# A change to a kernel

A Trainium2 kernel in Tile for eight cores. Each change is traced through the code before it is run; then its result is given, and at the end why.

## The inputs

From the reference program:

~~~python
D_MODEL = 1024
BATCH = 1
SEQ = 1024
DEPTH = 2
CTX_LEN = 256
GRID_W = 64
BLOCK = 128
WINDOW = 128
RET_HEADS = 4
RET_DK = 128
RET_DV = 128
RET_W = RET_HEADS * RET_DV
HEAD_DIM = 64
WIN_Q_HEADS = 8
WIN_KV_HEADS = 2
AX_Q_HEADS = 8
AX_KV_HEADS = 2
WIN_W = WIN_Q_HEADS * HEAD_DIM
AX_W = AX_Q_HEADS * HEAD_DIM
ROPE_BASE = 10000.0
EPS = 1e-6
NEG = -1e30
IN_SIZES = (RET_HEADS * RET_DK, RET_HEADS * RET_DK, RET_W, RET_W,
            WIN_W, WIN_KV_HEADS * HEAD_DIM, WIN_KV_HEADS * HEAD_DIM, WIN_W,
            AX_W, AX_KV_HEADS * HEAD_DIM, AX_KV_HEADS * HEAD_DIM, AX_W,
            3 * D_MODEL)
IN_W = sum(IN_SIZES)
kernel_name = 'hybrid_retention_window_axial_dit_block'
_drawn_inputs = setup_float32
def setup_float32(seed: int = 0) -> dict:
    key = jax.random.key(0)
    ks = jax.random.split(key, 20)
    f32 = jnp.float32
    nrm = lambda k, shp: jax.random.normal(k, shp, f32)
    base_decay = 1.0 - 2.0 ** (-5.0 - jnp.arange(RET_HEADS, dtype=f32))
    base_logit = jnp.log(base_decay / (1.0 - base_decay))
    return {
        'x': nrm(ks[0], (BATCH, SEQ, D_MODEL)),
        'c': nrm(ks[1], (BATCH, D_MODEL)),
        'ctx': nrm(ks[2], (BATCH, CTX_LEN, D_MODEL)),
        'c_ctx': nrm(ks[3], (D_MODEL,)),
        'norm_w': 1.0 + 0.02 * nrm(ks[4], (DEPTH, D_MODEL)),
        'w_mod': nrm(ks[5], (DEPTH, D_MODEL, 3 * D_MODEL)) * (0.5 * D_MODEL ** -0.5),
        'b_mod': 0.01 * nrm(ks[6], (DEPTH, 3 * D_MODEL)),
        'w_in': nrm(ks[7], (DEPTH, D_MODEL, IN_W)) * D_MODEL ** -0.5,
        'ret_decay_fwd': base_logit[None] + 0.05 * nrm(ks[8], (DEPTH, RET_HEADS)),
        'ret_decay_bwd': base_logit[None] + 0.05 * nrm(ks[9], (DEPTH, RET_HEADS)),
        'win_sink': 0.5 * nrm(ks[10], (DEPTH, WIN_Q_HEADS)),
        'ax_q_gain': 1.0 + 0.02 * nrm(ks[11], (DEPTH, HEAD_DIM)),
        'ax_k_gain': 1.0 + 0.02 * nrm(ks[12], (DEPTH, HEAD_DIM)),
        'w_proj_ret': nrm(ks[13], (DEPTH, RET_W, D_MODEL)) * RET_W ** -0.5,
        'w_proj_win': nrm(ks[14], (DEPTH, WIN_W, D_MODEL)) * WIN_W ** -0.5,
        'w_proj_ax': nrm(ks[15], (DEPTH, AX_W, D_MODEL)) * AX_W ** -0.5,
        'w_out': nrm(ks[16], (DEPTH, D_MODEL, D_MODEL)) * D_MODEL ** -0.5,
        'final_norm_w': 1.0 + 0.02 * nrm(ks[17], (D_MODEL,)),
    }
def setup_float32(seed=0):
    import zlib
    import numpy as np
    out = dict(_drawn_inputs(seed))
    spreads = {}
    factors = {'norm_w': 8.0,
     'b_mod': 6.82,
     'win_sink': 8.0,
     'ax_q_gain': 8.0,
     'ax_k_gain': 8.0,
     'final_norm_w': 2.876}
    for name, (base, spread) in spreads.items():
        noise = np.random.default_rng([zlib.crc32(name.encode()), seed]).standard_normal(out[name].shape)
        drawn = base * np.exp(spread * noise) if base else spread * noise
        out[name] = __import__('jax').numpy.asarray(drawn.astype(out[name].dtype))
    for name, factor in factors.items():
        out[name] = (out[name] * factor).astype(out[name].dtype)
    return out
def setup_inputs():
    return {k: jnp.asarray(v).astype(jnp.bfloat16) for k, v in setup_float32(0).items()}
~~~

## The kernel

This version passes the check below. Parts that the changes do not touch are left out, as marked.

~~~python
import numpy as np
import ml_dtypes
from concourse import bass, mybir
F32 = mybir.dt.float32
BF = mybir.dt.bfloat16
FH = mybir.dt.float16
AF = mybir.ActivationFunctionType
OP = mybir.AluOpType
AX = mybir.AxisListType
ALL8 = ("core_a", "core_b", "hbm")
EPS = 1e-6
GROUPS = [list(range(8))]
C_RQ, C_RK, C_RV, C_RG = 0, 512, 1024, 1536
C_WQ, C_WK, C_WG = 2048, 2560, 2816
C_AQ, C_AK, C_AG = 3328, 3840, 4096
C_MG = 4608
def input_shard_spec():
    return {
        "x": (None, ALL8, None),
        "ctx": (None, ALL8, None),
        "w_mod": (None, None, ALL8),
    }
# ... lines 23 to 81 left out
    def words(a, dt):
        return np.ascontiguousarray(a.astype(dt)).view(f32)
# ... lines 84 to 89 left out
def kernel(tc, ins, outs):
# ... lines 91 to 100 left out
    with ExitStack() as es:
        cp = es.enter_context(tc.sbuf_pool(name="const", bufs=1))
        wp = es.enter_context(tc.sbuf_pool(name="wts", bufs=7))
        wk = es.enter_context(tc.sbuf_pool(name="work", bufs=1))
        pp = es.enter_context(tc.psum_pool(name="pp", bufs=4))
        ps = es.enter_context(tc.psum_pool(name="ps", bufs=2))
        cur = [None]
        def stage(name):
            if cur[0] is not None:
                cur[0].__exit__(None, None, None)
            cur[0] = nc.named_scope(name) if name else None
            if name:
                cur[0].__enter__()
        def ct(shape, dt, name, tag=None):
            return cp.tile(shape, dt, name=name, tag=tag or name)
        def f32t(name):
            return wk.tile([128, 512], F32, name=name, tag="F", bufs=6)
        def fht(name, dt=FH):
            return wk.tile([128, 512], dt, name=name, tag="H", bufs=6)
        def wt(shape, dt, name, bufs=1, tag=None):
            return wk.tile(shape, dt, name=name, tag=tag or name, bufs=bufs)
        def ppt(dt=F32, name="ppt"):
            return pp.tile([128, 512 if dt == F32 else 1024], dt, name=name, tag="pp")
        def s2t(name="s2"):
            return ps.tile([128, 2, 512], F32, name=name, tag="s2")
        def tt(eng, out, a, b, op):
            return eng.tensor_tensor(out, a, b, op)
        stage("loads")
        xc_tok = wp.tile([128, 8, 512], BF, name="xc_tok", tag="w")
# ... lines 130 to 132 left out
        packc = ct([16, 128], BF, "packc")
        identb = ct([128, 128], BF, "identb")
        wmod = [wp.tile([128, 8, 512], BF, name="wmod0", tag="w"), None]
        act.dma_start(out=packc[0:8, :], in_=ins["c"].rearrange("a (r p) -> (a r) p", p=128))
        nc.sync.dma_start(out=identb[:], in_=d_ident[:, :])
        act.dma_start(out=packc[8:16, :], in_=ins["c_ctx"].rearrange("(r p) -> r p", p=128))
        nc.sync.dma_start(out=x_tok, in_=ins["x"][0])
        act.dma_start(out=c_tok, in_=ins["ctx"][0])
        nc.sync.dma_start(out=wmod[0][:, :, 0:384], in_=ins["w_mod"][0].rearrange("(k p) n -> p k n", p=128))
        act.preload_act_table_set("exp_and_others")
        act.dma_start(out=pack[0:48, :], in_=ins["b_mod"].rearrange("l (r p) -> (l r) p", p=128))
        act.dma_start(out=pack[48:64, :], in_=ins["norm_w"].rearrange("l (r p) -> (l r) p", p=128))
        act.dma_start(out=pack[64:66, :].rearrange("l (u d) -> l u d", u=2), in_=ins["ax_q_gain"][:, :].unsqueeze(1).to_broadcast([2, 2, 64]))
        act.dma_start(out=pack[66:68, :].rearrange("l (u d) -> l u d", u=2), in_=ins["ax_k_gain"][:, :].unsqueeze(1).to_broadcast([2, 2, 64]))
        def wchunk(parts, name):
            w = wp.tile([128, 8, 512], BF, name=name, tag="w")
            off = 0
            for l, a, b in parts:
                nc.sync.dma_start(
                    out=w[:, :, off:off + b - a],
                    in_=ins["w_in"][l].rearrange("(k p) n -> p k n", p=128)[:, :, a:b],
                )
                off += b - a
            return w
        w_kv0 = wchunk([(0, C_WK, C_WK + 256), (0, C_AK, C_AK + 256)], "w_kv0")
        ccore = ct([128, 900], F32, "ccore")
        cshare = ct([128, 1360], F32, "cshare")
        avec = ct([128, 16], BF, "avec")
        sinkbc = ct([128, 16], BF, "sinkbc")
        ropeh = ccore[:, 0:320].bitcast(FH).rearrange("p (a b) -> p a b", b=160)
        rope = ccore[:, 320:640].rearrange("p (a b) -> p a b", b=160)
        masks = ccore[:, 640:896].bitcast(BF).rearrange("p (a b) -> p a b", b=128)
        hot = ccore[:, 896:900]
        perm = cshare[:, 0:64].bitcast(FH)
        blk = cshare[:, 64:128].bitcast(BF)
        identh = cshare[:, 128:192].bitcast(FH)
        mask4 = cshare[:, 192:512].bitcast(BF).rearrange("p (a b) -> p a b", b=160)
        diff = cshare[:, 512:768].rearrange("p (a b) -> p a b", b=128)
        keep = cshare[:, 768:896].bitcast(FH).rearrange("p (a b) -> p a b", b=128)
        tcol = cshare[:, 896:904]
        qrow = cshare[:, 904:1224].rearrange("p (a b) -> p a b", b=160)
        hot8 = cshare[:, 1224:1232]
        ident32 = cshare[:, 1232:1360]
        ones_b = ct([128, 128], BF, "ones_b")
        dve.memset(ones_b[:], 1.0)
        blk32 = ct([128, 128], F32, "blk32")
        ones_h2 = ct([128, 128], FH, "ones_h2")
        dve.memset(ones_h2[:], 1.0)
        ones_h = ct([128, 64], FH, "ones_h")
        dve.memset(ones_h[:], 1.0)
        eps_t = ct([128, 1], F32, "eps_t")
        dve.memset(eps_t[:], EPS)
        one_t = ct([128, 1], F32, "one_t")
        dve.memset(one_t[:], 1.0)
        stage("mod0")
        es.enter_context(tc.manual_schedule(engines={mybir.EngineType.PE, mybir.EngineType.Activation}))
        up = tc.manual_schedule(engines={mybir.EngineType.DVE, mybir.EngineType.Pool})
        up.__enter__()
        pk = ppt(BF)
        pe.transpose(pk[:, 0:16], packc[:, :], identb[0:16, 0:16])
        cT = ct([128, 16], F32, "cT")
        dve.tensor_copy(cT[:], pk[:, 0:16])
        cT = cT[:]
        th = ct([128, 16], F32, "th")
        act.activation(th[:], cT, AF.Tanh, scale=0.5)
        sil = ct([128, 16], F32, "sil")
        silr = ct([128, 8, 4], FH, "silr")
        dve.scalar_tensor_tensor(silr[:, :, 0:2], th[:].rearrange("p (c k) -> p k c", c=2), 1.0, cT.rearrange("p (c k) -> p k c", c=2), OP.add, OP.mult)
        dve.scalar_tensor_tensor(sil[:], th[:], 1.0, cT, OP.add, OP.mult)
        tt(dve, silr[:, :, 2:4], sil[:].rearrange("p (c k) -> p k c", c=2), silr[:, :, 0:2], OP.subtract)
        vec = ct([128, 68], F32, "vec")
        def load_vec():
            pk = ppt(BF)
            pe.transpose(pk[:, 0:68], pack[0:68, :], identb[0:68, 0:68])
            dve.tensor_copy(vec[:], pk[:, 0:68])
        mods = []
        modg = [ct([128, 24, 2], F32, f"modg{l}") for l in range(2)]
        def do_mod_send(l):
            m = ppt()
            for t in range(3):
                for k in range(8):
                    pe.matmul(m[:, t * 4:t * 4 + 4], lhsT=wmod[l][:, k, t * 128:(t + 1) * 128], rhs=silr[:, k, :],
                              start=(k == 0), stop=(k == 7))
            ms = ct([128, 12], F32, f"mods{l}")
            act.activation(ms[:], m[:, 0:12], AF.Copy, scale=0.5)
            rb = ct([128, 8, 12], F32, f"modr{l}")
            with tc.collective(replica_groups=GROUPS, shared_outs=[rb[:]], sems=1) as cc:
                cc.remote_dma_broadcast_einops(rb[:], ms[:], remote_sem=cc.sems[0], repeat="R p f -> S p R f")
                cc.wait_inc(cc.sems[0], 16, acquire=[rb[:]])
            mods.append(ms)
            return rb
        def do_mod_fin(l, rb):
            rv = rb[:].rearrange("p r (t c) -> p (r t) c", c=4)
            tt(dve, modg[l][:], rv[:, :, 0:2], rv[:, :, 2:4], OP.add)
            tt(dve, modg[l][:], modg[l][:], vec[:, l * 24:l * 24 + 24].unsqueeze(2).to_broadcast([128, 24, 2]), OP.add)
            A = ct([128, 8, 2], F32, f"modA{l}")
            dve.scalar_tensor_tensor(A[:], modg[l][:, 8:16, :], 1.0, vec[:, 48 + 8 * l:56 + 8 * l].unsqueeze(2).to_broadcast([128, 8, 2]), OP.add, OP.mult)
            gt = ct([128, 8, 2], F32, f"modG{l}")
            dve.tensor_scalar(gt[:], modg[l][:, 16:24, :], 0.25, None, OP.mult)
            return A, modg[l][:, 0:8, :], gt
        act.preload_act_table_set("natural_log_exp_and_others")
# ... lines 234 to 266 left out
        def late_consts():
            dve.tensor_copy(av[:], avec[:])
            dve.tensor_copy(mask4c[:].rearrange("p (h q) -> p h q", h=4), mask4[:, :, 0:32])
            tt(dve, sk32[:].rearrange("p l g h -> p l (g h)"), sinkbc[:].rearrange("p (l x) -> p l x", l=2), hot8.unsqueeze(1).to_broadcast([128, 2, 8]), OP.mult)
            dve.tensor_reduce(sc32[:], sk32[:], AX.X, OP.add)
            dve.tensor_copy(sinkcol[:], sc32[:])
            dve.tensor_reduce(sink8[:], sc32[:], AX.X, OP.add)
            dve.tensor_scalar(sink8[:], sink8[:], 8.0, None, OP.mult)
            dve.tensor_scalar(sinkbc8[:], sinkbc[:], 8.0, None, OP.mult)
        fd = deque()
        def decay_tables(l):
            if l == 0:
                act.activation(lg[:], av[:], AF.Abs)
                act.activation(lg[:], lg[:], AF.Exp, scale=-1.0)
                act.activation(lg[:], lg[:], AF.Ln, bias=one_t[:])
                dve.tensor_scalar(av[:], av[:], 0.0, None, OP.min)
                tt(dve, lg[:], av[:], lg[:], OP.subtract)
            L = ct([128, 8], F32, f"L{l}")
            dve.tensor_copy(L[:].rearrange("p (d h) -> p d h", d=2), lg[:].rearrange("p (d l h) -> p d l h", d=2, l=2)[:, :, l, :])
            kd = ct([128, 2, 2, 4], F32, f"kd{l}")
            for ty in range(2):
                for d in range(2):
                    act.activation(kd[:, ty, d, :], L[:, d * 4:d * 4 + 4], AF.Exp, scale=tcol[:, ty * 2 + d:ty * 2 + d + 1])
            gam = ct([128, 2, 8], F32, f"gam{l}")
            act.activation(gam[:, 0, :], L[:], AF.Exp, scale=128.0)
            act.activation(gam[:, 1, :], L[:], AF.Exp, scale=32.0)
            gs = ct([128, 2, 2, 4], F32, f"gs{l}")
            tt(dve, gs[:].rearrange("p a b c -> p (a b) c"), gam[:].rearrange("p a (d h) -> p (a d) h", d=2),
               hot.unsqueeze(1).to_broadcast([128, 4, 4]), OP.mult)
            gsel = ct([128, 4], F32, f"gsel{l}")
            dve.tensor_reduce(gsel[:], gs[:].rearrange("p a b c -> p (a b) c"), AX.X, OP.add)
            srow = None
            if l == 0:
                sr = ppt()
                pe.matmul(sr[:, 0:2], lhsT=mask4c[:], rhs=sinkcol[:, l, :], start=True, stop=True)
                srow = ct([128, 2], F32, "srow")
                dve.tensor_scalar(srow[:], sr[:, 0:2], 8.0, None, OP.mult)
            D = ct([128, 2, 4, 128], FH, f"D{l}")
            qd = ct([128, 2, 4, 160], FH, f"qd{l}")
            for d in range(2):
                for h in range(4):
                    i = d * 4 + h
                    fd.append(lambda d=d, h=h, i=i: act.activation(qd[:, d, h, :], qrow[:, d, :], AF.Exp, scale=L[:, i:i + 1]))
            for d in range(2):
                for h in range(4):
                    i = d * 4 + h
                    fd.append(lambda d=d, h=h, i=i: act.activation(D[:, d, h, :], diff[:, d, :], AF.Exp, scale=L[:, i:i + 1]))
                fd.append(lambda d=d: tt(pool, D[:, d], D[:, d], keep[:, d].unsqueeze(1).to_broadcast([128, 4, 128]), OP.mult))
            return D, qd, kd, gsel, srow
        def regroup(t0, nt, dst, src):
            out = []
            for g in range(2):
                a, b = max(t0, 2 * g), min(t0 + nt, 2 * g + 2)
                if a >= b:
                    continue
                for odd in range(2):
                    h0 = 2 * (a - 2 * g) + odd
                    h1 = 2 * (b - 1 - 2 * g) + odd + 1
                    out.append((dst[g * 64:g * 64 + 64, h0:h1:2], src[odd * 64:odd * 64 + 64, a - t0:b - t0]))
            return out
        def scols(w, base, t):
            return w[:, :, base + t * 128:base + (t + 1) * 128]
        def proj(out, wap, hs, n0, n1):
            n = len(hs) * 8
            i = 0
            for k in range(8):
                for h in hs:
                    pe.matmul(out, lhsT=wap[:, k], rhs=h[:, k, n0:n1], start=(i == 0), stop=(i == n - 1))
                    i += 1
        def h_sq(xt, k0, nk, n, sq):
            act.activation(sq[:, k0:k0 + nk, 0:n], xt[:, k0:k0 + nk, 0:n], AF.Square)
        def h_rstd(sq, n):
            m = ppt()
            for k in range(8):
                pe.matmul(m[:, 0:n], lhsT=ones_b[:], rhs=sq[:, k, 0:n], start=(k == 0), stop=(k == 7))
            r = wt([128, 160], F32, "rst")
            act.activation(r[:, 0:n], m[:, 0:n], AF.Ln, scale=1.0 / 1024, bias=eps_t[:])
            act.activation(r[:, 0:n], r[:, 0:n], AF.Exp, scale=-0.5)
            return r
        def layer(l, xT, sqx, wts):
            first = l == 0
            Q = 160 if first else 128
            NC = 6 if first else 4
            NW = NC // 2
            fa, fb = deque(), deque()
            def fill(q, n=1):
                for _ in range(n):
                    if q:
                        q.popleft()()
                    elif q is fa and fb:
                        fb.popleft()()
            def v3(ap, b):
                return ap.rearrange("p (a b) -> p a b", b=b)
            stage(f"L{l}_h")
            if first:
                pass
            rst = h_rstd(sqx, 160)
            hh = wt([128, 8, 160], FH, "hh")
            hl = wt([128, 8, 160], FH, "hl") if first else None
            xr = v3(wt([128, 24, 160], FH, "h32", tag="tm")[:, 0:16, :].rearrange("p a b -> p (a b)").bitcast(F32), 160)
            if first:
                mod[0] = do_mod_fin(0, modrb)
            A, Bv, Gt = mod[l]
            def affine(k, cc):
                t0, t1 = ((0, 128), (128, 160))[cc]
                return xr[:, k, t0:t1], A[:, k, cc:cc + 1], Bv[:, k, cc:cc + 1], hh[:, k, t0:t1]
            for k0 in (0, 4):
                ks = slice(k0, k0 + 4)
                tt(dve, xr[:, ks], xT[:, ks], rst[:].unsqueeze(1).to_broadcast([128, 4, 160]), OP.mult)
                for k in range(k0, k0 + 4):
                    x_, a_, b_, o_ = affine(k, 1)
                    pool.tensor_scalar(o_, x_, a_, b_, OP.mult, OP.add)
                    x_, a_, b_, o_ = affine(k, 0)
                    if k % 2:
                        act.activation(o_, x_, AF.Identity, scale=a_, bias=b_)
                    else:
                        dve.tensor_scalar(o_, x_, a_, b_, OP.mult, OP.add)
            if first:
                for k0 in (0, 4):
                    ks = slice(k0, k0 + 4)
                    for k in range(k0, k0 + 4):
                        x_, a_, b_, o_ = affine(k, 0)
                        if k % 2:
                            act.activation(x_, x_, AF.Identity, scale=a_, bias=b_)
                        else:
                            dve.tensor_scalar(x_, x_, a_, b_, OP.mult, OP.add)
                        x_, a_, b_, o_ = affine(k, 1)
                        dve.tensor_scalar(x_, x_, a_, b_, OP.mult, OP.add)
                    tt(dve, hl[:, ks], xr[:, ks], hh[:, ks], OP.subtract)
                dve.tensor_copy(blk32[:], blk)
                late_consts()
            hs = [hh, hl] if first else [hh]
            def head_sq(src, m):
                sq = (f32t("hr_sqf") if first else fht("hr_sq", BF))[:, 0:m]
                act.activation(sq, src, AF.Square)
                return sq
            def head_rms(src, sq, m, gain):
                mp = ppt()
                pe.matmul(mp[:, 0:m], lhsT=(blk32[:] if first else blk), rhs=sq, start=True, stop=True)
                r = f32t("hr_r")[:, 0:m]
                act.activation(r, mp[:, 0:m], AF.Ln, bias=eps_t[:])
                act.activation(r, r, AF.Exp, scale=-0.5)
                xn = f32t("hr_x")[:, 0:m]
                dve.scalar_tensor_tensor(xn, src, gain, r, OP.mult, OP.mult)
                return xn
            def rope1(src, m):
                xh = fht("r_xh")[:, 0:m]
                act.copy(xh, src)
                xl = None
                if first:
                    xl = fht("r_xl")[:, 0:m]
                    tt(dve, xl, src, xh, OP.subtract)
                return src, xh, xl
            def rope2(pre, nt, n, dst_hi, dst_lo, t0=None):
                src, xh, xl = pre
                m = nt * n
                sp = ppt()
                pe.matmul(sp[:, 0:m], lhsT=perm, rhs=xh, start=True, stop=not first)
                if first:
                    pe.matmul(sp[:, 0:m], lhsT=perm, rhs=xl, start=False, stop=True)
                shp = [128, nt, n]
                t1, t2 = v3(f32t("r_t1")[:, 0:m], n), v3(f32t("r_t2")[:, 0:m], n)
                tt(dve, t1, v3(src, n), rope[:, 0, 0:n].unsqueeze(1).to_broadcast(shp), OP.mult)
                tt(dve, t2, v3(sp[:, 0:m], n), rope[:, 1, 0:n].unsqueeze(1).to_broadcast(shp), OP.mult)
                if t0 is None:
                    if first:
                        tt(dve, t1, t1, t2, OP.add)
                        act.copy(dst_hi, t1)
                        tt(dve, dst_lo, t1, dst_hi, OP.subtract)
                    else:
                        tt(dve, dst_hi, t1, t2, OP.add)
                    return
                yh = v3(fht("r_yh")[:, 0:m], n)
                if first:
                    yl = v3(fht("r_yl")[:, 0:m], n)
                    tt(dve, t1, t1, t2, OP.add)
                    act.copy(yh, t1)
                    tt(pool, yl, t1, yh, OP.subtract)
                    for d_, s_ in regroup(t0, nt, dst_lo, yl):
                        dve.tensor_copy(d_, s_)
                else:
                    tt(dve, yh, t1, t2, OP.add)
                for d_, s_ in regroup(t0, nt, dst_hi, yh):
                    dve.tensor_copy(d_, s_)
            def ret_units(w, n, scale, name):
                o = wt([128, 4, 160], FH, name)
                def unit(t0):
                    p_ = ppt()
                    for t in range(2):
                        proj(p_[:, t * n:(t + 1) * n], scols(w, 0, t0 + t), [hh], 0, n)
                    act.activation(o[:, t0:t0 + 2, 0:n], v3(p_[:, 0:2 * n], n), AF.Copy, scale=scale)
                fa.append(lambda: unit(0))
                fa.append(lambda: unit(2))
                return o
# ... lines 461 to 463 left out
            GQ = 3 if first else 4
            def gate(w, name, swap):
                G = wt([128, 4, 160], FH, name)
                def unit(t0, nt):
                    m = nt * Q
                    p_ = ppt()
                    for t in range(nt):
                        proj(p_[:, t * Q:(t + 1) * Q], scols(w, 0, t0 + t), [hh], 0, Q)
                    pv = v3(p_[:, 0:m], Q)
                    th = v3(fht("g_th")[:, 0:m], Q)
                    act.activation(th, pv, AF.Tanh, scale=0.5)
                    if not swap:
                        dve.scalar_tensor_tensor(G[:, t0:t0 + nt, 0:Q], th, 1.0, pv, OP.add, OP.mult)
                        return
                    g1 = v3(fht("g_g1")[:, 0:m], Q)
                    dve.scalar_tensor_tensor(g1, th, 1.0, pv, OP.add, OP.mult)
                    for d_, s_ in regroup(t0, nt, G[:, :, 0:Q], g1):
                        dve.tensor_copy(d_, s_)
# ... lines 482 to 486 left out
            def mg_unit(n0, nt):
                if not tm:
                    tm.append(wt([128, 24, 160], FH, "tm"))
                m = nt * Q
                p_ = ppt()
                for t in range(nt):
                    n = n0 + t
                    proj(p_[:, t * Q:(t + 1) * Q], scols(wts[f"mg{n // 4}"], 0, n % 4), [hh], 0, Q)
                act.activation(tm[0][:, n0:n0 + nt, 0:Q], v3(p_[:, 0:m], Q), AF.Tanh, scale=0.5)
            Gw = gate(wts["wg"], "Gw", True)
            Ga = gate(wts["ag"], "Ga", True)
# ... lines 498 to 505 left out
            for i, h in enumerate(hs):
                if i:
                    fill(fa, 2)
                for k in range(8):
                    for o_, c_, key in regs:
                        if i and not key:
                            continue
                        pe.matmul(o_, lhsT=w[:, k, c_ * 128:(c_ + 1) * 128], rhs=h[:, k, :], start=(i == 0 and k == 0 and c_ < 2),
                                  stop=(k == 7 and (i == len(hs) - 1 or not key)), skip_group_check=True)
            sqa = head_sq(pk[:, 160:320], 160)
            prw = rope1(pk[:, 0:160], 160)
# ... lines 517 to 536 left out
            def qP(nm, i):
                p_ = s2t()[:, 0, :] if nm == "w" else ppt()[:]
                for t in range(step):
                    proj(p_[:, t * Q:(t + 1) * Q], scols(wts[nm + "q"], 0, i * step + t), hs, 0, Q)
                return p_[:, 0:m]
            def qS2(nm, i, pre):
                hi, lo = qs[nm]
                rope2(pre, step, Q, hi[:, :, 0:Q], lo[:, :, 0:Q] if first else None, i * step)
            def ret_rope(x, n, name):
# ... lines 546 to 553 left out
                for d in range(2):
                    o = wt([128, 4, 160], FH, f"{name}{d}")
                    t2 = wt([128, 4, 160], FH, "rr_t2")
                    t1 = wt([128, 4, 160], FH, "rr_t1")
                    cs = ropeh[:, 2 * d, 0:n].unsqueeze(1).to_broadcast([128, 4, n])
                    sn = ropeh[:, 2 * d + 1, 0:n].unsqueeze(1).to_broadcast([128, 4, n])
                    tt(e_, t1[:, :, 0:n], x[:, :, 0:n], cs, OP.mult)
                    tt(e_, t2[:, :, 0:n], xs[:, :, 0:n], sn, OP.mult)
                    tt(e_, o[:, :, 0:n], t1[:, :, 0:n], t2[:, :, 0:n], OP.add)
                    res.append(o)
                return res
            def v_tok():
                vl = wt([128, 4, 128], FH, "vl")
                vc = wt([32, 4, 128], FH, "vc")
                tp = ppt(FH)
                for h in range(4):
                    pe.transpose(tp[:, h * 128:(h + 1) * 128], rvT[:, h, 0:128], identh)
                for h in range(4):
                    pe.transpose(tp[0:32, 512 + h * 128:640 + h * 128], rvT[:, h, 128:160], identh)
                act.copy(vl[:].rearrange("p a b -> p (a b)"), tp[:, 0:512])
                act.copy(vc[:].rearrange("p a b -> p (a b)"), tp[0:32, 512:1024])
                return vl, vc
            def k_tok():
# ... lines 577 to 585 left out
                for d in range(2):
                    tt(dve, kl_[:, d], v3(tps[d][:, 0:512], 128), kd[:, 0, d, :].unsqueeze(2).to_broadcast([128, 4, 128]), OP.mult)
                    tt(dve, kc_[:, d], v3(tps[d][0:32, 512:1024], 128), kd[0:32, 1, d, :].unsqueeze(2).to_broadcast([32, 4, 128]), OP.mult)
                return kl_, kc_
            near = []
            def get_keys():
                c1.wait_inc(c1.sems[0], 16, acquire=[ebd])
                e1.__exit__(None, None, None)
                nb = wt([128, 3, NW, 128], FH, "nb")
                dve.tensor_copy(nb[:], eb[:, bass.ds(pid_v, 3), 0:NW, 0:128])
                kcx = wt([128, NC, 8, 32], FH, "kcx")
                pool.tensor_copy(kcx[:], eb[:, 1:9, :, 128:160].rearrange("p r c t -> p c r t"))
                near.extend([nb, kcx])
# ... lines 599 to 674 left out
            stage(f"L{l}_attprep")
            sd = wt([128, 4, 160], BF, "sd")
            dve.tensor_scalar(sd[:], mask4, sink8[:, l:l + 1], None, OP.mult)
            kcv = kcx[:].rearrange("p c r t -> p c (r t)")
            if first:
                up.__exit__(None, None, None)
            full = slice(0, 128)
            def ctx_ap(comp, u, psl):
                return kcv[psl, comp, u * 128:(u + 1) * 128]
            def values(name, tiles):
                n = len(tiles)
                V = wt([128, n, 128], FH, "V" + name)
                for t0 in range(0, n, 8):
                    nt = min(8, n - t0)
                    tp = ppt(FH)
                    for t in range(nt):
                        pe.transpose(tp[:, t * 128:(t + 1) * 128], tiles[t0 + t], identh)
                    act.copy(V[:, t0:t0 + nt], v3(tp[:, 0:nt * 128], 128))
                return V
            def gs(g):
                return slice(g * 64, g * 64 + 64)
            class Br:
                pass
            def branch(win, q, G, name):
                b = Br()
                b.win, (b.qh, b.ql), b.G, b.name = win, q, G, name
                b.c0 = 0 if win else NW
                if win:
                    b.tiles = [nb[:, i, NW - 1, :] for i in range(3)] + [ctx_ap(NW - 1, u, full) for u in range(2)]
                else:
                    b.tiles = [eb[:, 1 + r, NC - 1, 0:128] for r in range(8)] + [ctx_ap(NC - 1, u, full) for u in range(2)]
                b.nk = len(b.tiles)
                b.nlat = b.nk - 2
                b.og = wt([128, 4, 160], FH, "og" + name, tag="rv" if win else "rq")
                return b
            def key(b, j, part, gsl):
                if j >= b.nlat:
                    return ctx_ap(b.c0 + part, j - b.nlat, gsl)
                if b.win:
                    return nb[gsl, j, part, :]
                return eb[gsl, 1 + j, b.c0 + part, 0:128]
            def max_steps(b):
                mx = wt([128, 2, 4, 3], F32, "mx" + b.name)
                b.mx = mx
                def q_(g, h):
                    return b.qh[gs(g), h, 0:128]
                def ctxk(g, u0, u1):
                    return kcv[gs(g), b.c0, u0 * 32:u1 * 32]
# ... lines 723 to 736 left out
                def split(ap, g, nh):
                    if g is None:
                        return ap.rearrange("p g (h k) -> p g h k", h=nh) if nh > 1 else ap
                    return ap.rearrange("p (h k) -> p h k", h=nh) if nh > 1 else ap
                steps = []
                if b.win:
                    def wmask(ts):
                        for g in range(2):
                            sv = v3(ts[g][:, 0:384], 128)
                            pe.matmul(sv[:, 0:3:2], lhsT=identb[:], rhs=masks[:, 0:2, :], start=True, stop=False, skip_group_check=True)
                    def wstep(h, s):
                        def emit(ts):
                            for g in range(2):
                                sv = v3(ts[g][:, 0:384], 128)
                                pe.matmul(sv[:, 0:3:2], lhsT=q_(g, h), rhs=nb[gs(g), 0:3:2, 0, :], start=False, stop=True, skip_group_check=True)
                            for g in range(2):
                                pe.matmul(ts[g][:, 128:256], lhsT=q_(g, h), rhs=nb[gs(g), 1, 0, :], start=True, stop=True, skip_group_check=True)
                            for g in range(2):
                                pe.matmul(ts[g][:, 384:512], lhsT=q_(g, h), rhs=ctxk(g, 0, 4), start=True, stop=True, skip_group_check=True)
                        emit([s[:, 0, :], s[:, 1, :]])
                        dve.tensor_reduce(mx[:, :, h, 0], s[:], AX.X, OP.max)
                    def cstep(two):
                        def emit(ts):
                            for h in range(4):
                                for g in range(2):
                                    pe.matmul(ts[g][:, h * 128:(h + 1) * 128], lhsT=q_(g, h), rhs=ctxk(g, 4, 8), start=True, stop=True,
                                              skip_group_check=True)
                        run(emit, lambda ap, g: (split(ap, g, 4), mx[:, :, :, 1] if g is None else mx[:, g, :, 1]), two)
                    def wpair(h):
                        ss_ = [s2t(), s2t()]
                        for s in ss_:
                            wmask([s[:, 0, :], s[:, 1, :]])
                        for i in range(2):
                            wstep(h + i, ss_[i])
# ... lines 771 to 774 left out
                else:
                    def astep(h, c, two):
                        def emit(ts):
                            for g in range(2):
                                pe.matmul(ts[g], lhsT=q_(g, h), rhs=eb[gs(g), 1 + 4 * c:5 + 4 * c, b.c0, 0:128], start=True, stop=True,
                                          skip_group_check=True)
                        run(emit, lambda ap, g: (ap, mx[:, :, h, c] if g is None else mx[:, g, h, c:c + 1]), two)
                    def cstep(hp, two):
                        def emit(ts):
                            for i in range(2):
                                for g in range(2):
                                    pe.matmul(ts[g][:, i * 256:(i + 1) * 256], lhsT=q_(g, hp * 2 + i), rhs=ctxk(g, 0, 8),
                                              start=True, stop=True, skip_group_check=True)
                        run(emit, lambda ap, g: (split(ap, g, 2), mx[:, :, hp * 2:hp * 2 + 2, 2] if g is None else mx[:, g, hp * 2:hp * 2 + 2, 2]), two)
                    for h in range(4):
# ... lines 790 to 794 left out
            def max_diag(b):
                mw = wt([128, 2, 64], BF, "mw" + b.name)
                pool.memset(mw[:], 0.0)
                dve.tensor_reduce(mw[:, :, 0:4], b.mx[:], AX.X, OP.max, negate=True)
                return mw
            def max_diag2(b, mw):
                tp = ppt(BF)
                pe.transpose(tp[:, 0:128], mw[:].rearrange("p a b -> p (a b)"), identb[:])
                b.md = wt([128, 4, 128], BF, "md" + b.name)
                tt(dve, b.md[:], tp[:, 0:128].unsqueeze(1).to_broadcast([128, 4, 128]), mask4[:, :, 0:128], OP.mult)
            def smm(b, s_ap, j, g, rsl, mdv, fresh):
                gsl = gs(g)
                pe.matmul(s_ap, lhsT=key(b, j, 0, gsl), rhs=b.qh[gsl, :, rsl], start=fresh, stop=False, skip_group_check=True)
                if first:
                    pe.matmul(s_ap, lhsT=key(b, j, 0, gsl), rhs=b.ql[gsl, :, rsl], start=False, stop=False, skip_group_check=True)
                    pe.matmul(s_ap, lhsT=key(b, j, 1, gsl), rhs=b.qh[gsl, :, rsl], start=False, stop=False, skip_group_check=True)
                pe.matmul(s_ap, lhsT=ones_b[gsl, :], rhs=mdv[gsl], start=False, stop=True, skip_group_check=True)
            def smm2(b, aps_, j, rsl, mdv, fresh):
                def each(f):
                    for g in range(2):
                        f(aps_[g], gs(g))
                each(lambda s_, x: pe.matmul(s_, lhsT=key(b, j, 0, x), rhs=b.qh[x, :, rsl], start=fresh, stop=False, skip_group_check=True))
                if first:
                    each(lambda s_, x: pe.matmul(s_, lhsT=key(b, j, 0, x), rhs=b.ql[x, :, rsl], start=False, stop=False, skip_group_check=True))
                    each(lambda s_, x: pe.matmul(s_, lhsT=key(b, j, 1, x), rhs=b.qh[x, :, rsl], start=False, stop=False, skip_group_check=True))
                each(lambda s_, x: pe.matmul(s_, lhsT=ones_b[x, :], rhs=mdv[x], start=False, stop=True, skip_group_check=True))
            def sink_term(b, mdv, csl, nq):
                sk = ppt()
                for g in range(2):
                    gsl = gs(g)
                    pe.matmul(sk[gsl, 0:4 * nq], lhsT=ones_b[gsl, 0:64], rhs=mdv[gsl], start=True, stop=False, skip_group_check=True)
                    pe.matmul(v3(sk[gsl, 0:4 * nq], nq), lhsT=ones_b[gsl, 0:64], rhs=sd[gsl, :, csl],
                              start=False, stop=True, skip_group_check=True)
                ek = (f32t("a_ek") if nq < 128 else wt([128, 512], FH, "w_ek"))[:, 0:4 * nq]
                act.activation(ek, sk[:, 0:4 * nq], AF.Exp, scale=0.125)
                return ek
            def finish(b, op_ap, dp_ap, mdv, csl, nq):
                rc = f32t("a_rc")[:, 0:4 * nq]
                if b.win:
                    ek = sink_term(b, mdv, csl, nq) if nq < 128 else b.ek
                    den = f32t("a_den")[:, 0:4 * nq]
                    tt(dve, den, dp_ap, ek, OP.add)
                    dp_ap = den
                def scale():
                    if nq < 128:
                        dve.reciprocal(rc, dp_ap)
                    else:
                        act.activation(rc, dp_ap, AF.Ln)
                        act.activation(rc, rc, AF.Exp, scale=-1.0)
                    rcv = v3(rc, nq)
                    tt(dve, rcv, rcv, b.G[:, :, csl], OP.mult)
                    tt(dve, b.og[:, :, csl], v3(op_ap, nq), rcv, OP.mult)
                return scale
            def key_loop(b, between, before, mid=lambda k, p: None):
                pend = []
                op_, dp_ = ppt(name="o_ps"), ppt(name="d_ps")
                def pv_mm(j, pt):
                    for g in range(2):
                        pe.matmul(op_[gs(g), :], lhsT=b.V[:, j, gs(g)], rhs=pt[:, g, :], start=(j == 0), stop=(j == b.nk - 1), skip_group_check=True)
                    if not b.win and j < lastd:
                        if j == lastd - 1:
                            den_mm(acc, True, False)
                        return
                    den_mm(pt, b.win and j == 0, j == b.nk - 1)
                def den_mm(t, start, stop):
                    for g in range(2):
                        pe.matmul(dp_[gs(g), :], lhsT=ones_h[:], rhs=t[:, g, :], start=start, stop=stop, skip_group_check=True)
                lastd = b.nk - 2
                acc = None if b.win else wt([128, 8, 160], FH, "acc", tag="hl")[:].rearrange("p a b -> p (a b)")[:, 0:1024].rearrange("p (a b) -> p a b", a=2)
                for j0 in range(0, b.nk, 2):
                    js = list(range(j0, min(j0 + 2, b.nk)))
                    ts_ = [s2t() for _ in js]
                    for j, s in zip(js, ts_):
                        if b.win and j in (0, 2):
                            for g in range(2):
                                pe.matmul(v3(s[:, g, :], 128), lhsT=identb[:],
                                          rhs=masks[:, 2 + j // 2, :].unsqueeze(1).to_broadcast([128, 4, 128]),
                                          start=True, stop=False, skip_group_check=True)
                    pts = []
                    for j, s in zip(js, ts_):
                        before(j)
                        smm2(b, [v3(s[:, g, :], 128) for g in range(2)], j, slice(0, 128), b.md, not (b.win and j in (0, 2)))
                        pt = wt([128, 2, 512], FH, "PT", bufs=4)
                        act.activation(pt[:], s[:], AF.Exp, scale=0.125)
                        pts.append((j, pt))
                        if not b.win and 0 < j < lastd:
                            tt(dve, acc, pts[0][1][:] if j == 1 else acc, pt[:], OP.add)
                    before(None)
                    mid("a", j0 // 2)
# ... lines 884 to 893 left out
            def ctx_queries(b):
# ... lines 895 to 918 left out
                for g in range(2):
                    act.activation(pt[:, g, :], cs_[g][:, 0:256], AF.Exp, scale=0.125)
                yield
                od = ppt(name="od_c")
                for u in range(2):
                    for g in range(2):
                        pe.matmul(od[gs(g), 0:128], lhsT=b.V[:, b.nlat + u, gs(g)], rhs=pt[:, g, u * 128:(u + 1) * 128], start=(u == 0), stop=(u == 1), skip_group_check=True)
                    for g in range(2):
                        pe.matmul(od[gs(g), 128:256], lhsT=ones_h[:], rhs=pt[:, g, u * 128:(u + 1) * 128], start=False, stop=(u == 1), skip_group_check=True)
                finish(b, od[:, 0:128], od[:, 128:256], mdc[:], cs, 32)()
            bw = branch(True, qs["w"], Gw, "w")
# ... lines 930 to 948 left out
            def scan():
# ... lines 950 to 954 left out
                for i in range(15):
                    if i in (5, 10):
                        yield
                    for d in range(2):
                        (t_, r_), (tn, rn) = seqs[d][i:i + 2]
                        gcol = (0 if t_ == 0 else 2) + d
                        dve.scalar_tensor_tensor(rb[:, rn, tn, d, :], rb[:, r_, t_, d, :], gsel[:, gcol:gcol + 1], sb[:, r_, t_, d, :], OP.mult, OP.add)
                rr = ct([128, 8, 2, 2, 64], FH, f"rr{l}", "rr")
                with tc.collective(replica_groups=GROUPS, shared_outs=[rr[:].rearrange("p r t d v -> p r (t d v)")], sems=1) as cc:
# ... lines 964 to 981 left out
            def astep():
                if asteps:
                    asteps.popleft()(False)
            def bt_w(j):
                if j < 3 or not first:
                    fill(fb)
                fill(fd, 7)
                if j < 2:
                    astep()
                    astep()
                elif first:
                    for g_ in ((cw,), (ca,), (cw, ca))[j - 2]:
                        next(g_)
            def bf_w(j):
                if asteps:
                    astep()
                elif j == 4:
                    mwa.append(max_diag(ba))
                    next(sc)
                    if not first:
                        for _ in sc:
                            pass
# ... lines 1004 to 1007 left out
            def ret_out(np_, csl, nq, vt, ty):
                n4 = 4 * nq
                Am = []
                for d in range(2):
                    p_ = ppt()
                    pv = v3(p_[0:np_, 0:n4], nq)
                    for h in range(4):
                        pe.matmul(pv[:, h], lhsT=kr[d][:, h, csl], rhs=qr[d][:, h, csl], start=True, stop=True, skip_group_check=True)
                    a_ = v3(fht(f"rA{d}")[:], 128)
                    tt(dve, a_[0:np_, :, 0:nq], pv, D[0:np_, d, :, 0:nq], OP.mult)
                    Am.append(a_)
                yield
                op_ = ppt(name="o_psr")
                rpv = rpvs[0]
                for h in range(4):
                    ov = op_[:, h * nq:(h + 1) * nq]
                    pe.matmul(ov, lhsT=rpv[:, ty, 0, h], rhs=qdec[0][:, h, csl], start=(h == 0), stop=False, skip_group_check=True)
                    pe.matmul(ov, lhsT=rpv[:, ty, 1, h], rhs=qdec[1][:, h, csl], start=False, stop=False, skip_group_check=True)
                for h in range(4):
                    ov = op_[:, h * nq:(h + 1) * nq]
                    for d in range(2):
                        pe.matmul(ov, lhsT=vt[0:np_, h], rhs=Am[d][0:np_, h, 0:nq], start=False, stop=(d == 1), skip_group_check=True)
                sq = fht("rt_sq", BF)[:, 0:n4]
                act.activation(sq, op_[:, 0:n4], AF.Square)
                yield
                mp = ppt()
                pe.matmul(mp[:, 0:n4], lhsT=ones_b[:], rhs=sq, start=True, stop=True)
                r = f32t("rt_r")[:, 0:n4]
                act.activation(r, mp[:, 0:n4], AF.Ln, scale=1.0 / 128, bias=eps_t[:])
                act.activation(r, r, AF.Exp, scale=-0.5)
                rv3 = v3(r, nq)
                tt(dve, rv3, rv3, Gr[:, :, csl], OP.mult)
# ... lines 1040 to 1078 left out
            def mproj(bi, og, n0, nt):
                p_ = ppt()
                for t in range(nt):
                    for kc in range(4):
                        pe.matmul(p_[:, t * Q:(t + 1) * Q], lhsT=wts[f"p{bi}"][:, kc, (n0 + t) * 128:(n0 + t + 1) * 128], rhs=og[:, kc, 0:Q],
                                  start=(kc == 0), stop=(kc == 3))
                tmp = v3(f32t("mrg")[:, 0:nt * Q], Q)
                dve.scalar_tensor_tensor(tmp, tm_[:, bi * 8 + n0:bi * 8 + n0 + nt, 0:Q], 1.0, v3(p_[:, 0:nt * Q], Q), OP.add, OP.mult)
                return tmp
            def proj_win():
                for n0, nt in groups:
                    accs[n0] = mproj(1, bw.og, n0, nt)
                    yield
# ... lines 1092 to 1098 left out
            def slot(kind, p):
                if kind + str(p) == "a1":
                    fin()
                for g_ in ev.get(f"{kind}{p}", ()):
                    next(g_, None)
                if kind == "c" and first:
                    if p == 2:
                        dec[1] = decay_tables(1)
# ... lines 1107 to 1123 left out
            for n0, nt in groups:
                tt(pool, accs[n0], accs[n0], mproj(0, ogr, n0, nt), OP.add)
            if first:
                fill(fd, 99)
            for n0, nt in groups:
                tt(dve, mg[:, n0:n0 + nt, 0:Q], accs[n0], mproj(2, ba.og, n0, nt), OP.add)
            stage(f"L{l}_out")
            if not first:
# ... lines 1132 to 1138 left out
            for n0, nt in groups:
                p_ = ppt()
                pv = v3(p_[:, 0:nt * Q], Q)
                for kc in range(8):
                    for t in range(nt):
                        pe.matmul(pv[:, t], lhsT=wts[f"o{kc // 4}"][:, kc % 4, (n0 + t) * 128:(n0 + t + 1) * 128], rhs=mg[:, kc, 0:Q],
                                  start=(kc == 0 and t == 0), stop=(kc == 7), skip_group_check=True)
                for t in range(nt):
                    n = n0 + t
                    dve.scalar_tensor_tensor(xT[:, n, 0:128], pv[:, t, 0:128], Gt[:, n, 0:1], xT[:, n, 0:128], OP.mult, OP.add)
                    if first:
                        dve.scalar_tensor_tensor(xT[:, n, 128:160], pv[:, t, 128:160], Gt[:, n, 1:2], xT[:, n, 128:160], OP.mult, OP.add)
                h_sq(xT, n0, nt, Q, sqn)
            return sqn
        def w_layer(l, wkv):
            W = {}
            W["kv"] = wkv if wkv is not None else wchunk([(l, C_WK, C_WK + 256), (l, C_AK, C_AK + 256)], "w_kv")
            for n, c in (("rk", C_RK), ("rv", C_RV), ("wq", C_WQ), ("aq", C_AQ), ("rq", C_RQ), ("wg", C_WG), ("ag", C_AG), ("rg", C_RG)):
                if n == "rg" and l == 0:
                    wmod[1] = wp.tile([128, 8, 512], BF, name="wmod1", tag="w")
# ... lines 1159 to 1162 left out
            for bi, nm in ((1, "w_proj_win"), (2, "w_proj_ax"), (0, "w_proj_ret")):
                w = wp.tile([128, 4, 1024], BF, name=f"w_p{bi}", tag="w")
# ... lines 1165 to 1170 left out
            for i in range(2):
                w = wp.tile([128, 4, 1024], BF, name=f"w_o{i}", tag="w")
# ... lines 1173 to 1185 left out
        for hf in range(2):
            tt(dve, y[hf][:], p_[:, hf, :], end["g"][:, hf, :], OP.mult)
            tt(dve, y[hf][:], y[hf][:], end["x"][:, hf, :], OP.add)
            act.activation(fht("ysq", BF)[:], y[hf][:], AF.Square, accum_out=ss[:, hf:hf + 1])
        rs = ct([128, 1], F32, "rs")
        tt(dve, rs[:], ss[:, 0:1], ss[:, 1:2], OP.add)
        act.activation(rs[:], rs[:], AF.Ln, scale=1.0 / 1024, bias=eps_t[:])
        act.activation(rs[:], rs[:], AF.Exp, scale=-0.5)
        yt = [fht("yt", BF) for _ in range(2)]
        yall = ct([128, 2, 8, 512], BF, "yall", "eb")
# ... lines 1196 to 1205 left out
~~~

## The check

Each version is built for the chip and then run in the instruction-level simulator with its race detector on. The run must end, and the outputs must be finite and agree with the reference within bounds. A version can fail by a data race, a semaphore race, a deadlock, NaN or inf, wrong values, a read of memory that it has not written, or a refusal by the build. The simulator fills memory that was never written with NaN and refuses most reads of bytes that still belong to an earlier tile. Tile gives a tile its slot at its first write; tiles of one tag take their slots in the order in which the code first writes them, while other ready work may be reordered; a deadlock over slots is found when the kernel is built. The race detector takes semaphore waits and drains, with what follows from them, as order. Queue order serves between TensorE's matmuls and transposes, except in the row-tile case below; on another engine it does not order a compute instruction's write after an earlier compute instruction's read, whatever the distance. It also counts as data races, when nothing orders them, two engines on one PSUM bank and 32-partition quadrant, reads included; two matmuls from different row tiles of one tiling mode into one bank and quadrant; and two Pool instructions in which different Q7 cores both read or both write the same 16 partitions, the cores being counted from each operand's start partition. A wait on an engine's compute instruction covers its earlier compute instructions. Most reads of SBUF or PSUM bytes last written under another tensor's name are refused, padding included.

## Change 1, to the kernel above

~~~diff
--- before.py
+++ after.py
@@ -180,6 +180,8 @@
         dve.memset(ones_h2[:], 1.0)
         ones_h = ct([128, 64], FH, "ones_h")
         dve.memset(ones_h[:], 1.0)
+        warm_rhs = wk.tile([128, 512], BF, name="warm_rhs", tag="sd")
+        dve.memset(warm_rhs[:], 0.0)
         eps_t = ct([128, 1], F32, "eps_t")
         dve.memset(eps_t[:], EPS)
         one_t = ct([128, 1], F32, "one_t")
@@ -343,6 +345,10 @@
             act.activation(r[:, 0:n], m[:, 0:n], AF.Ln, scale=1.0 / 1024, bias=eps_t[:])
             act.activation(r[:, 0:n], r[:, 0:n], AF.Exp, scale=-0.5)
             return r
+        def warm(n):
+            w_ = ppt(name="warm")
+            for _ in range(n):
+                pe.matmul(w_[:], lhsT=ones_b[:], rhs=warm_rhs[:], start=True, stop=True, skip_group_check=True)
         def layer(l, xT, sqx, wts):
             first = l == 0
             Q = 160 if first else 128
@@ -361,6 +367,7 @@
             if first:
                 pass
             rst = h_rstd(sqx, 160)
+            warm(6 if first else 10)
             hh = wt([128, 8, 160], FH, "hh")
             hl = wt([128, 8, 160], FH, "hl") if first else None
             xr = v3(wt([128, 24, 160], FH, "h32", tag="tm")[:, 0:16, :].rearrange("p a b -> p (a b)").bitcast(F32), 160)
@@ -373,14 +380,19 @@
             for k0 in (0, 4):
                 ks = slice(k0, k0 + 4)
                 tt(dve, xr[:, ks], xT[:, ks], rst[:].unsqueeze(1).to_broadcast([128, 4, 160]), OP.mult)
-                for k in range(k0, k0 + 4):
+            for k in (0, 1, 2, 4, 3, 5, 6, 7):
+                x_, a_, b_, o_ = affine(k, 0)
+                if k in (0, 1, 2, 4):
+                    act.activation(o_, x_, AF.Identity, scale=a_, bias=b_)
+                else:
+                    dve.tensor_scalar(o_, x_, a_, b_, OP.mult, OP.add)
+                if k < 4:
                     x_, a_, b_, o_ = affine(k, 1)
                     pool.tensor_scalar(o_, x_, a_, b_, OP.mult, OP.add)
-                    x_, a_, b_, o_ = affine(k, 0)
-                    if k % 2:
-                        act.activation(o_, x_, AF.Identity, scale=a_, bias=b_)
-                    else:
-                        dve.tensor_scalar(o_, x_, a_, b_, OP.mult, OP.add)
+                elif k == 4:
+                    h4 = f32t("h_ctx")[:, 0:128].rearrange("p (k t) -> p k t", t=32)
+                    tt(dve, h4, xr[:, 4:8, 128:160], A[:, 4:8, 1:2].to_broadcast([128, 4, 32]), OP.mult)
+                    tt(dve, hh[:, 4:8, 128:160], h4, Bv[:, 4:8, 1:2].to_broadcast([128, 4, 32]), OP.add)
             if first:
                 for k0 in (0, 4):
                     ks = slice(k0, k0 + 4)
~~~

### Trace

1. The hunks, in diff order.
 - Hunk 1: a new tile `warm_rhs`, [128, 512] BF (1024 bytes per partition), from pool `wk`, tag "sd", filled with zero by `dve.memset`.
 - Hunk 2: a helper `warm(n)`: one `ppt` tile (tag "pp", one 2 KiB bank), then n matmuls with `lhsT=ones_b[:]` and `rhs=warm_rhs[:]`.
 - Hunk 3: `warm(6 if first else 10)` in `layer`, after `h_rstd`.
 - Hunk 4: the affine loop now runs k in the order 0, 1, 2, 4, 3, 5, 6, 7 after both `xr` halves are written. ACT takes k = 0, 1, 2, 4 for the 128 latent columns and DVE takes the rest. Pool keeps the context columns for k < 4. For k = 4..7 two DVE tensor_tensor instructions do the context columns through `h_ctx` (tag "F", six slots).

2. Hunk 1, the slot. The pool is `wk = es.enter_context(tc.sbuf_pool(name="work", bufs=1))`, and the tile passes no bufs of its own, so tag "sd" has one slot. The other user of that tag is `sd = wt([128, 4, 160], BF, "sd")`, where `tag=tag or name` gives "sd" and `bufs=1`. Its size is 4*160*2 = 1280 bytes, so the slot keeps 1280 bytes and SBUF does not grow. The tiles that pass through this one slot are `warm_rhs`, `sd` of layer 0 and `sd` of layer 1, in order of first write.

3. Hunk 1, first read. The memset writes all 512 columns before any `warm`, and `ones_b` is filled by `dve.memset(ones_b[:], 1.0)`. Both matmul operands are BF in SBUF over 128 partitions. The bytes are written, under the right name, for the layer 0 reads.

4. Hunk 2, PSUM. `ppt` gives [128, 512] F32, exactly one bank, and a 512-column matmul output fits it. Each of the 6 or 10 matmuls has `start=True, stop=True`, so each overwrites. The tile is never read, so it can be released after its last matmul. "pp" has four slots, and the tile just before it, `m` in `h_rstd`, is released by the ACT `Ln`, which depends only on earlier PE work. PSUM closes here: successive writes to one bank are on TensorE at one row tile, and the Trainium skill's PSUM page says matmuls complete in program order.

5. Hunk 3, the lifetime of `warm_rhs`. Question: does every `warm` call read the tile while it still owns the slot? The readers are:
 - layer 0: 6 matmuls, in stage `L0_h`;
 - layer 1: 10 matmuls, in stage `L1_h`, by `warm(6 if first else 10)` with `first = l == 0`.

 Between these two, layer 0 reaches `stage(f"L{l}_attprep")` and runs `dve.tensor_scalar(sd[:], mask4, sink8[:, l:l + 1], None, OP.mult)`. That is the first write of layer 0's `sd`, which needs the only "sd" slot. There is no second slot to rotate to.

6. Following that wait. A tile's release depends on all its accessors, and the accessors of `warm_rhs` include the ten matmuls of layer 1. So the write of layer 0's `sd` waits for the layer 1 warm matmuls. Could those run early, since their operands are ready from the start? PE is under manual order for the rest of the kernel: `es.enter_context(tc.manual_schedule(engines={mybir.EngineType.PE, mybir.EngineType.Activation}))`, entered in stage "mod0". Therefore the ten matmuls stay behind all of layer 0's PE instructions.

7. The other half of the wait. Layer 0's PE stream reads `sd` in `sink_term`: `pe.matmul(v3(sk[gsl, 0:4 * nq], nq), lhsT=ones_b[gsl, 0:64], rhs=sd[gsl, :, csl], ...)`. This is reached from `finish`, where a window branch with nq = 32 runs `ek = sink_term(b, mdv, csl, nq) if nq < 128 else b.ek`. The last printed line of `ctx_queries` calls `finish(..., 32)()`, and `bt_w` advances the generators for `first` with `next(g_)` on `cw` and `ca`. The definitions of `cw` and `ca`, and the middle of `ctx_queries`, are left out, so their exact positions are not traced.

 The cycle is:
 - `sd` (layer 0) write waits for the release of `warm_rhs`;
 - that release waits for the layer 1 warm matmuls;
 - those matmuls stand on PE behind the layer 0 `sink_term` matmul;
 - that matmul waits for the `sd` write.

8. Does the cycle depend on the `sink_term` position alone? There is a second closing path. The `sd` write is a DVE instruction placed before `up.__exit__(None, None, None)`, so DVE is still in manual order there. Layer 0 DVE work traced after it stays behind it only as far as that manual order holds, so this path is not needed. Separately, the layer 1 warm call comes after `rst = h_rstd(sqx, 160)`, whose PE matmuls read squares derived from layer 0's residual output. That output includes window attention with its sink denominator, so it too needs `sd`. With PE in order, the cycle closes on data as well.

9. Could this appear instead as a read of another tile's bytes? That would require the slot to pass to `sd` while `warm_rhs` still has a traced reader. The release waits for every accessor, so the slot is not handed over, and the build meets a wait that can never be satisfied. The stale read would be the symptom only if release ignored later readers, which the stated rule excludes.

10. Hunk 4, operands. `h4` is `f32t("h_ctx")[:, 0:128]` seen as [128, 4, 32], 4*32 = 128 columns. `xr[:, 4:8, 128:160]` is [128, 4, 32], and `A[:, 4:8, 1:2]` is [128, 4, 1], broadcast to it; `Bv` has the same shape. All are SBUF tensors starting at partition 0, so the VectorE two-input quadrant hazard does not arise. The output is written to `hh[:, 4:8, 128:160]`.

11. Hunk 4, coverage. Latent columns: ACT covers 0, 1, 2, 4 and DVE covers 3, 5, 6, 7, so all eight are written. Context columns: Pool covers 0..3 and DVE covers 4..7. Both `xr` halves are written before the new loop, so the k = 4 branch reads filled rows. In layer 0 the in-place updates of `xr` come later in the code, and Tile orders them after the Pool, ACT and DVE reads.

12. Hunk 4, values and slots. The product is kept in F32 and rounded at the store to FH, and `hl` is computed from `hh` as stored, so the high/low pair absorbs the rounding. `h_ctx` is the only new "F" tile; its two DVE accesses are adjacent, so its slot is released at once. No fault in this hunk.

13. Weighing. Hunks 2 and 4 hold. The fault is the shared one-slot tag: a tile used in both layers is placed in a slot that layer 0's `sd` must take in between, with PE order fixed. It does not depend on timing. The forecast is a deadlock over the "sd" slot, found when the kernel is built; a stale read is the less likely alternative.

Verdict before the run: it deadlocks (chance of passing: 3 in 100).

### Result

The version deadlocked.

~~~text
concourse.bass_interp.DeadlockException: Deadlock detected!
Tile mwa_3249 (needed by I-3250, InstMemset from kernel.py::809) is waiting for a slot of tag 'mwa' (without tag= or offset=, a tile's tag is its name) of pool 'work' (bufs=1); all of that tag's slots are held by mwa_1543.
Tile eb1_2441 (needed by I-2442, InstMemset from kernel.py::537) is waiting for a slot of tag 'eb' of pool 'const' (bufs=1); all of that tag's slots are held by eb0_533.
Tile qc_1530 (needed by I-1531, InstTensorCopy from kernel.py::909) is waiting for a slot of tag 'qc' (without tag= or offset=, a tile's tag is its name) of pool 'work' (bufs=1); all of that tag's slots are held by qc_1517.
Tile sd_1094 (needed by I-1095, InstTensorScalarPtr from kernel.py::689) is waiting for a slot of tag 'sd' (without tag= or offset=, a tile's tag is its name) of pool 'work' (bufs=1); all of that tag's slots are held by warm_rhs_144.
Tile w_o0_288 (needed by I-289, InstDMACopy from kernel.py::1185) is waiting for a slot of tag 'w' of pool 'wts' (bufs=7); all of that tag's slots are held by w_mg2_272, w_mg3_274, w_mg4_276, w_mg5_278, w_p0_286, w_p1_280, w_p2_283.
If the tiles on a line above must be live at the same time, raise bufs= for their tag or give some of them another tag.
Core 0, ins I-291, InstDMACopy from kernel.py::1185 deadlocked waiting for instruction I-289, InstDMACopy from kernel.py::1185 to start in instruction I-291
Core 0, ins I-1284, InstMatmult from kernel.py::838 deadlocked waiting for instruction I-1095, InstTensorScalarPtr from kernel.py::689 to complete in instruction I-1284
Core 0, ins I-1285, InstMatmult from kernel.py::837 deadlocked waiting for instruction I-1284, InstMatmult from kernel.py::838 to start in instruction I-1285
Core 0, ins I-1286, InstMatmult from kernel.py::838 deadlocked waiting for instruction I-1095, InstTensorScalarPtr from kernel.py::689 to complete in instruction I-1286
[cut]
~~~

## Trying a fix

Step 7 found it: `sd_1094` (I-1095) waits on `warm_rhs_144`, while the matmul I-1284 waits for I-1095. A repair that keeps `warm_rhs` on the one-slot tag "sd" must end each `warm_rhs` lifetime before the next `sd`. Allocating and filling it inside `warm` does so without more SBUF; a separate tag would need space that cannot be counted here.

~~~diff
--- before.py
+++ after.py
@@ -181,6 +181,4 @@
         ones_h = ct([128, 64], FH, "ones_h")
         dve.memset(ones_h[:], 1.0)
-        warm_rhs = wk.tile([128, 512], BF, name="warm_rhs", tag="sd")
-        dve.memset(warm_rhs[:], 0.0)
         eps_t = ct([128, 1], F32, "eps_t")
         dve.memset(eps_t[:], EPS)
@@ -347,4 +345,6 @@
             return r
         def warm(n):
+            warm_rhs = wk.tile([128, 512], BF, name="warm_rhs", tag="sd")
+            dve.memset(warm_rhs[:], 0.0)
             w_ = ppt(name="warm")
             for _ in range(n):
~~~

The slot now passes in code order: warm tile, layer 0 `sd`, warm tile, layer 1 `sd`. Every reader of one precedes the next first write in the PE order, so no wait turns back. The slot stays at 1280 bytes. New is a DVE memset before each warm group, which Tile synchronises. A second fault hidden in the reordered affine loop or its `h_ctx` tile remains possible, but its traced operands and coverage look sound. Chance of passing: 88 in 100.

The patched version passed the check.

The run confirms that the build no longer deadlocks and the outputs agree; it was not run on a chip. The patch cures the fault. It gives up the single fill: layer 1's memset waits for layer 0's last `sd` reader. A tag of its own would avoid that for 1024 bytes, if SBUF has the room, which the printed code does not let one count. "in the PE order" is inexact, since the first writes are DVE instructions. The affine hunk was not tested alone.

## Why change 1 failed

The rule that decides the case is that a tag has `bufs` slots and a tile gives its slot up only after every accessor, in later layers too. It comes from the language's documentation. Before the change the only printed tiles of tag "sd" were the two layers' own: each is written and read within its layer, so layer 0's readers all stood ahead of layer 1's write. The other tags in the message are likely work held up behind this cycle.

On a chip. The build stops while the instructions are being ordered, so no program exists and nothing reaches a chip.

The trace in hindsight. The verdict was right. Step 5 decided it by listing the readers of `warm_rhs` in both layers with layer 0's `sd` write between them; steps 6 and 7 closed the cycle through PE order. The reader that the message names likely differs from the call that step 7 traced. I-1284 is numbered below `qc_1517`, which is likely the earlier `qc` tile of `ctx_queries`, so it likely does not come from the nq = 32 call in `finish`; it fits a `sink_term` call that fills `b.ek` for 128 queries, whose line is left out. The cycle is the same. Step 9 holds too: the slot was still held, so no stale read arose. Step 4 is inexact in saying that the `Ln` depends only on earlier PE work: it also reads `eps_t`, which a DVE memset fills. Nothing turns on this. What steps 4 and 10 to 12 conclude agrees with the pass of the patched version, which keeps those hunks, though no run tested them alone.

To carry over. When a new tile borrows an existing tag, list its last reader in program order, later layers included. Check that this reader does not wait, through data or through an engine's fixed order, for the first write of another tile that needs the same slot.
